# A change to a kernel

A Trainium2 kernel in Tile. Each change is traced through the code before it is run; then its result is given, and at the end why.

## The inputs

From the reference program:

~~~python
D_MODEL = 1024
BATCH = 1
SEQ = 256
DEPTH = 2
MIX_WIDTH = D_MODEL
CONV_WIDTH = MIX_WIDTH // 2
CONV_GROUPS = 4
CONV_WIN = 31
DN_WIDTH = MIX_WIDTH - CONV_WIDTH
DN_HEADS = 4
DN_HEAD_DIM = DN_WIDTH // DN_HEADS
SHORT_CONV = 4
CHUNK = 64
D_FF_DENSE = 2816
N_EXPERTS = 8
TOP_K = 2
D_FF_EXPERT = 3584
N_DENSE = (DEPTH + 1) // 2
N_MOE = DEPTH // 2
DEEPNORM_ALPHA = (2 * DEPTH) ** 0.25
DEEPNORM_BETA = (8 * DEPTH) ** -0.25
LN_EPS = 1e-5
RMS_EPS = 1e-6
L2_EPS = 1e-6
IN_SIZES = (CONV_WIDTH, CONV_WIDTH, DN_WIDTH, DN_WIDTH, DN_WIDTH, DN_WIDTH, DN_HEADS, DN_HEADS)
IN_COLS = sum(IN_SIZES)
IN_SPLITS = tuple(int(s) for s in np.cumsum(IN_SIZES)[:-1])
kernel_name = "hybrid_conformer_deltanet_deepnorm_moe"
_drawn_inputs = setup_inputs
def setup_inputs(seed: int = 0) -> dict:
    key = jax.random.key(seed)
    ks = jax.random.split(key, 24)
    f32 = jnp.float32
    nrm = lambda k, shape, scale: jax.random.normal(k, shape, f32) * scale
    dt = jnp.exp(jax.random.uniform(ks[8], (DEPTH, DN_HEADS), f32, np.log(1e-3), np.log(1e-1)))
    return {
        "x": nrm(ks[0], (BATCH, SEQ, D_MODEL), 1.0),
        "w_in": nrm(ks[1], (DEPTH, D_MODEL, IN_COLS), D_MODEL ** -0.5),
        "conv_dw_w": nrm(ks[2], (DEPTH, CONV_WIN, CONV_WIDTH), CONV_WIN ** -0.5),
        "conv_dw_b": nrm(ks[3], (DEPTH, CONV_WIDTH), 0.02),
        "conv_ln_g": 1.0 + nrm(ks[4], (DEPTH, CONV_WIDTH), 0.02),
        "conv_ln_b": nrm(ks[5], (DEPTH, CONV_WIDTH), 0.02),
        "short_conv_w": nrm(ks[6], (DEPTH, SHORT_CONV, 3 * DN_WIDTH), SHORT_CONV ** -0.5),
        "a_log": jnp.log(jax.random.uniform(ks[7], (DEPTH, DN_HEADS), f32, 1.0, 16.0)),
        "dt_bias": dt + jnp.log(-jnp.expm1(-dt)),
        "out_norm_g": 1.0 + nrm(ks[9], (DEPTH, DN_HEAD_DIM), 0.02),
        "w_out": nrm(ks[10], (DEPTH, MIX_WIDTH, D_MODEL), MIX_WIDTH ** -0.5 * DEEPNORM_BETA),
        "ln_mix_g": 1.0 + nrm(ks[11], (DEPTH, D_MODEL), 0.02),
        "ln_mix_b": nrm(ks[12], (DEPTH, D_MODEL), 0.02),
        "ffn_w_gate": nrm(ks[13], (N_DENSE, D_MODEL, D_FF_DENSE), D_MODEL ** -0.5),
        "ffn_w_up": nrm(ks[14], (N_DENSE, D_MODEL, D_FF_DENSE), D_MODEL ** -0.5),
        "ffn_w_down": nrm(ks[15], (N_DENSE, D_FF_DENSE, D_MODEL), D_FF_DENSE ** -0.5 * DEEPNORM_BETA),
        "router_w": nrm(ks[16], (N_MOE, D_MODEL, N_EXPERTS), D_MODEL ** -0.5),
        "moe_w_gate": nrm(ks[17], (N_MOE, N_EXPERTS, D_MODEL, D_FF_EXPERT), D_MODEL ** -0.5),
        "moe_w_up": nrm(ks[18], (N_MOE, N_EXPERTS, D_MODEL, D_FF_EXPERT), D_MODEL ** -0.5),
        "moe_w_down": nrm(ks[19], (N_MOE, N_EXPERTS, D_FF_EXPERT, D_MODEL), D_FF_EXPERT ** -0.5 * DEEPNORM_BETA),
        "ln_ffn_g": 1.0 + nrm(ks[20], (DEPTH, D_MODEL), 0.02),
        "ln_ffn_b": nrm(ks[21], (DEPTH, D_MODEL), 0.02),
    }
def setup_inputs(seed=0):
    import zlib
    import numpy as np
    out = dict(_drawn_inputs(seed))
    spreads = {}
    factors = {'conv_dw_b': 4.045, 'conv_ln_g': 5.105, 'conv_ln_b': 5.693, 'out_norm_g': 8.0}
    for name, (base, spread) in spreads.items():
        noise = np.random.default_rng([zlib.crc32(name.encode()), seed]).standard_normal(out[name].shape)
        drawn = base * np.exp(spread * noise) if base else spread * noise
        out[name] = __import__('jax').numpy.asarray(drawn.astype(out[name].dtype))
    for name, factor in factors.items():
        out[name] = (out[name] * factor).astype(out[name].dtype)
    return out
~~~

## The kernel

This version passes the check below. Parts that the changes do not touch are left out, as marked.

~~~python
from contextlib import ExitStack
import concourse.bass as bass
import concourse.tile as tile
from concourse import mybir
from concourse._compat import with_exitstack
F32 = mybir.dt.float32
F32R = mybir.dt.float32r
BF16 = mybir.dt.bfloat16
I32 = mybir.dt.int32
U32 = mybir.dt.uint32
AF = mybir.ActivationFunctionType
OP = mybir.AluOpType
PSUM = bass.MemoryType.PSUM
P = 128
T = 256
D = 1024
KD = 8
NH = 4
CT = 4
CW = 31
NE = 8
FF = 2816
# ... lines 23 to 31 stand in the diff
HL_BUFS = 4
C_ID, C_TRIU, C_STRIU, C_IOTA, C_NEGA, C_NEGL, C_MASK = 0, 128, 256, 384, 512, 640, 768
C_B16 = C_MASK + 128 * len(LEVELS)
C_M16, C_EYE4, C_N = C_B16 + 128, C_B16 + 256, C_B16 + 384
S_DWW, S_DWB, S_LNG, S_LNB, S_SCW, S_ALOG, S_DTB = 0, 124, 128, 132, 136, 184, 188
S_N = 192
@with_exitstack
def tile_hybrid_trunk(ctx: ExitStack, tc: tile.TileContext, A: dict, out: bass.AP, stop=None):
    nc = tc.nc
    pe, act, dve, pool = nc.tensor, nc.scalar, nc.vector, nc.gpsimd
    const = ctx.enter_context(tc.tile_pool(name="const", bufs=1))
    stream = ctx.enter_context(tc.tile_pool(name="stream", bufs=2))
# ... lines 44 to 60 stand in the diff
    maskb = const.tile([P, len(LEVELS) + 3, P], BF16, name="maskb")
    dve.tensor_copy(maskb, cst[:, C_MASK:].rearrange("p (a c) -> p a c", c=P))
    mask = [maskb[:, i] for i in range(len(LEVELS))]
    b16, m16, eye4 = [maskb[:, len(LEVELS) + i] for i in range(3)]
    ident_a = const.tile([P, P], F32, name="ident_a")
    dve.tensor_scalar(ident_a, ident, ALPHA, None, op0=OP.mult)
# ... lines 67 to 70 left out
    eps6 = const.tile([P, 1], F32, name="eps6")
    dve.memset(eps6, 1e-6)
    identb = const.tile([P, P], BF16, name="identb")
    dve.tensor_copy(identb, ident)
    negm = const.tile([P, 2, NH, P], BF16, name="negm")
    for i, c in enumerate((C_NEGA, C_NEGL)):
# ... lines 77 to 85 stand in the diff
        dve.tensor_copy(h, src)
        dve.tensor_tensor(l, src, h.bitcast(F32), op=OP.subtract)
        return h, l
    wlh, wll = split_small("wlog", wlog[:, 0:2], [P, 2, KD, 32])
    rwt = const.tile([P, KD, NE], F32, name="rwt")
    dve.tensor_copy(rwt, wlog[:, 2, :, 0:NE])
    dwh = const.tile([P, 2, CT * CW], F32, name="dwh")
    dve.tensor_scalar(dwh, small[:, :, S_DWW:S_DWW + CT * CW], 0.5, None, op0=OP.mult)
    nega = const.tile([P, 2, NH], F32, name="nega")
    act.activation(nega, small[:, :, S_ALOG:S_ALOG + NH], AF.Exp)
    dve.tensor_scalar(nega, nega, -1.0, None, op0=OP.mult)
# ... lines 97 to 102 stand in the diff
            raw = stream.tile([P, 2048], F32, name="raw", bufs=RAW_BUFS)
# ... lines 104 to 109 stand in the diff
        act.activation(hi, src, AF.Copy)
        eng.tensor_tensor(low, src, hi.bitcast(F32), op=OP.subtract)
        return hi, low
    def halves(ap, eng):
        raw = load_w(ap)
        for i in range(2):
            yield i, *split_half(raw, i, eng)
    def rsqrt(v, n, tag):
# ... lines 118 to 120 left out
        dve.tensor_scalar(y.bitcast(I32), t.bitcast(I32), -1.0, float(0x5F3759DF), op0=OP.mult, op1=OP.add)
        for _ in range(3):
            dve.tensor_tensor(t, y, y, op=OP.mult)
            dve.scalar_tensor_tensor(t, t, -0.5, v, op0=OP.mult, op1=OP.mult)
            dve.scalar_tensor_tensor(y, t, 1.5, y, op0=OP.add, op1=OP.mult)
# ... lines 126 to 130 left out
    def load_gb(g, b, l, own=None):
        if own is None:
            t = stream.tile([P, 2, D], F32, name="lngb", tag="raw", bufs=RAW_BUFS)
        else:
            t = own.tile([P, 2, D], F32, name="lngb", tag="xTh")
        for i, s in enumerate((g, b)):
            nc.sync.dma_start(t[:, i], bass.AP(tensor=s.tensor, offset=s.offset + l * D, ap=[[0, P], [1, D]]))
        return t
    def residual(tb, rs):
        for n in range(2):
            pe.matmul(rs[n], ident_a, xs[:, tb, n * 512:(n + 1) * 512], start=True, stop=False, skip_group_check=True)
    def token_ln(tb, rs, gb, psum, last=None, split=True):
        st = tiny.tile([P, 2, 6], F32, name="ln_st")
        for n in range(2):
            dve.bn_stats(st[:, n], rs[n])
        mv = tiny.tile([P, 2], F32, name="ln_mv")
        dve.bn_aggr(mv, st)
        v = tiny.tile([P, 1], F32, name="ln_v")
        dve.tensor_scalar(v, mv[:, 1:2], 1e-5, None, op0=OP.add)
        rstd = rsqrt(v, 1, "1")
        for hf in range(2):
            hs = slice(hf * 512, (hf + 1) * 512)
# ... lines 153 to 158 left out
            for k in range(4):
                pe.transpose(pt[:, k], xs[:, tb, (hf * 4 + k) * P:(hf * 4 + k + 1) * P], ident)
            dst = (slice(None), slice(hf * 4, hf * 4 + 4), slice(tb * P, tb * P + P))
            if not split:
                if hf:
                    dve.tensor_copy(hold["xTf"][dst], pt)
                else:
                    act.activation(hold["xTf"][dst], pt, AF.Copy)
                continue
            act.activation(xTh[dst], pt, AF.Copy)
            dve.tensor_tensor(xTl[dst], pt, xTh[dst].bitcast(F32), op=OP.subtract)
    def rowlogits(pl_, psum, wh, wl, name):
        pl = psum.tile([32, T], F32, name="sm")
        for k in range(KD):
            prod3(pl, wh[:, k], wl[:, k], xTh[:, k], xTl[:, k], k == 0, k == KD - 1)
        ls = pl_.tile([32, T], F32, name=name + "_ls")
        dve.tensor_copy(ls, pl)
        pt = psum.tile([P, 2, 32], F32, name="sm")
        for tb in range(2):
            pe.transpose(pt[:, tb], ls[:, tb * P:(tb + 1) * P], ident[:32, :32])
# ... lines 179 to 181 left out
    def mixer(l):
        with ExitStack() as late, tc.tile_pool(name="mixps", bufs=1, space=PSUM) as psum_:
# ... lines 184 to 186 left out
            class mx:
                @staticmethod
                def tile(shape, dt, name, tag=None, bufs=1):
                    tag = tag or name
                    return (mb if tag in ("Lm", "kT", "vT", "cv", "cp", "cvar") else ma).tile(shape, dt, name=name, tag=tag, bufs=bufs)
            class PS:
                @staticmethod
                def tile(shape, dt, name):
                    name = {"tr": "sm"}.get(name, name)
                    return psum_.tile(shape, dt, name=name, bufs={"mm": 2, "sm": 4, "ca": 2}[name])
            psum = PS
            sm_ = small[:, l]
            NI = 2 * NH
            def bc(m, n=NI):
# ... lines 201 to 207 stand in the diff
                            prod3(pp[:, m], hi[:, c], lo[:, c], xTh[:, k], xTl[:, k], k == 0 and m == 0, k == KD - 1)
                return pp
            hp = mx.tile([P, CT, T + CW - 1], F32, name="hp")
            dve.memset(hp[:, :, 0:CW - 1], 0.0)
            def glu(half, g):
                pg = inproj(g)
                sg = mx.tile([P, 2, T], F32, name="sg", tag="scacc", bufs=2)
                act.activation(sg, pg, AF.Tanh, scale=0.5)
                pv = inproj(g + 1)
                dve.scalar_tensor_tensor(hp[:, 2 * half:2 * half + 2, CW - 1:], sg, 1.0, pv, op0=OP.add, op1=OP.mult)
            def shortconv(g, base, dst):
                for half in range(2):
                    acc = mx.tile([P, 2, T], F32, name="scacc", bufs=2)
                    pp = inproj(g + half)
                    for m in range(2):
                        c = 2 * half + m
                        w = sm_[:, S_SCW + 4 * (base + c):S_SCW + 4 * (base + c) + 4]
                        act.activation(acc[:, m], pp[:, m], AF.Copy, scale=w[:, 3:4])
                        for s in (1, 2, 3):
                            dve.scalar_tensor_tensor(acc[:, m, s:], pp[:, m, :T - s], w[:, 3 - s:4 - s], acc[:, m, s:],
                                                     op0=OP.mult, op1=OP.add)
                    act.activation(dst[:, 2 * half:2 * half + 2], acc, AF.Silu)
            def logit_chain():
                lg = rowlogits(mx, psum, wlh[:, l], wll[:, l], "lg")
                eb = mx.tile([P, 2, NH], F32, name="eb")
                ab = mx.tile([P, 2, NH], F32, name="ab")
                ax = mx.tile([P, 2, NH], F32, name="ax")
                ea = mx.tile([P, 2, NH], F32, name="ea")
                act.activation(eb, lg[:, :, 0:NH], AF.Exp, scale=-1.0)
                dve.tensor_tensor(ab, lg[:, :, NH:2 * NH], sm_[:, None, S_DTB:S_DTB + NH].to_broadcast([P, 2, NH]), op=OP.add)
                dve.scalar_tensor_tensor(ax, ab, -1.0, ab, op0=OP.mult, op1=OP.max)
                act.activation(ea, ax, AF.Exp, scale=-1.0)
                uu = mx.tile([P, 2, 2, NH], F32, name="uu")
                dve.tensor_scalar(uu[:, 0], eb, 1.0, None, op0=OP.add)
                dve.tensor_scalar(uu[:, 1], ea, 1.0, None, op0=OP.add)
                lu = mx.tile([P, 2, 2, NH], F32, name="lu")
                act.activation(lu, uu, AF.Ln)
                ru = mx.tile([P, 2, 2, NH], F32, name="ru")
                dve.reciprocal(ru, uu)
                cr = mx.tile([P, 2, NH], F32, name="cr")
                dve.scalar_tensor_tensor(cr, uu[:, 1], -1.0, ea, op0=OP.add, op1=OP.subtract)
                dve.tensor_tensor(cr, cr, ru[:, 1], op=OP.mult)
                sp = mx.tile([P, 2, NH], F32, name="sp")
                dve.scalar_tensor_tensor(sp, ab, 0.0, lu[:, 1], op0=OP.max, op1=OP.add)
                dve.tensor_tensor(sp, sp, cr, op=OP.subtract)
                gg = mx.tile([P, 2, NH], F32, name="gg")
                dve.tensor_tensor(gg, sp, nega[:, l][:, None, :].to_broadcast([P, 2, NH]), op=OP.mult)
                pgc = psum.tile([P, 2, 2, NH], F32, name="sm")
                pe.matmul(pgc[:, 0], triu, gg, start=True, stop=True)
                pe.matmul(pgc[:, 1], ones, gg, start=True, stop=True)
                gc = mx.tile([P, 2, 2, NH], F32, name="gc")
                dve.tensor_copy(gc, pgc)
                return ru[:, 0], lu[:, 0], gc[:, 0], gc[:, 1]
# ... lines 261 to 290 stand in the diff
                for h in range(NH):
                    pe.matmul(pd[:, h], col[:, tb, h:h + 1].to_broadcast([P, P]), ident, start=False, stop=(h == NH - 1))
                dec = mx.tile([P, NH, P], F32, name="dec", bufs=2)
# ... lines 294 to 358 stand in the diff
                dec = decay(tb, 0, gcum, bA)
                pk = psum.tile([P, NH, P], F32, name="sm")
                for h in range(NH):
                    pe.matmul(pk[:, h], kT[:, h, ts], qT[:, h, ts], start=True, stop=True)
                dve.tensor_tensor(attnT[:, tb], dec, pk, op=OP.mult)
            peg = psum.tile([P, NH, P], F32, name="sm")
            for h in range(NH):
                pe.transpose(peg[:, h], gcum[:, 1, h:h + 1].to_broadcast([P, P]), ident)
            qg = mx.tile([P, NH, P], F32, name="qg")
            act.activation(qg, peg, AF.Exp)
            pool.tensor_tensor(qg, qT[:, :, P:], qg, op=OP.mult)
            bK = mx.tile([P, NH], F32, name="bK")
            dve.tensor_tensor(bK, bA[:, 0], glast[:, 0], op=OP.add)
# ... lines 372 to 374 left out
            act.activation(sB, bL[:, 1], AF.Exp)
            dve.tensor_scalar(sB, sB, -1.0, None, op0=OP.mult)
            ssq = mx.tile([P, 2, NH], F32, name="ssq")
            junk2 = mx.tile([P, NH, P], F32, name="junk2", tag="dec", bufs=2)
            for tb in range(2):
                pt = psum.tile([P, NH, P], F32, name="sm")
                for h in range(NH):
                    pe.transpose(pt[:, h], qT[:, h, tb * P:(tb + 1) * P], ident)
                    act.activation(junk2[:, h], pt[:, h], AF.Square, accum_out=ssq[:, tb, h:h + 1])
            dve.tensor_scalar(ssq, ssq, P * 1e-6, P * 1e-12, op0=OP.mult, op1=OP.add)
            vb = mx.tile([P, 2, NH, P], F32, name="vb")
            kd = mx.tile([P, NH, P], F32, name="kd")
            for tb in range(2):
                pt = psum.tile([P, NH, P], F32, name="sm")
                for h in range(NH):
                    pe.transpose(pt[:, h], vT[:, h, tb * P:(tb + 1) * P], ident)
                dve.tensor_tensor(vb[:, tb], pt, beta[:, tb][:, :, None].to_broadcast([P, NH, P]), op=OP.mult)
            pt = psum.tile([P, NH, P], F32, name="sm")
            for h in range(NH):
                pe.transpose(pt[:, h], kT[:, h, 0:P], ident)
            dve.tensor_tensor(kd, pt, sK[:, :, None].to_broadcast([P, NH, P]), op=OP.mult)
            yTh, yTl = [[mx.tile([P, CT, T], F32R, name=n, tag=t, bufs=2 if t == "Lm" else 1) for t in ts]
                        for n, ts in (("yTh", ("Lm", "kT")), ("yTl", ("Lm", "vT")))]
            zg = mx.tile([P, 2, NH, P], F32, name="zg", tag="qT")
            def gate_out(tb, po):
                oss = mx.tile([P, NH], F32, name="oss", bufs=2)
                oq = mx.tile([P, NH, P], F32, name="oq", tag="dec", bufs=2)
                for h in range(NH):
                    act.activation(oq[:, h], po[:, h], AF.Square, accum_out=oss[:, h:h + 1])
                dve.scalar_tensor_tensor(oss, oss, 1.0 / P, ssq[:, tb], op0=OP.mult, op1=OP.add)
                fac = rsqrt(oss, NH, "4")
                o = mx.tile([P, NH, P], F32, name="o", tag="dec", bufs=2)
                pt = psum.tile([P, NH, P], F32, name="sm")
                for h in range(NH):
                    dve.scalar_tensor_tensor(o[:, h], po[:, h], fac[:, h:h + 1], zg[:, tb, h], op0=OP.mult, op1=OP.mult)
                    pe.transpose(pt[:, h], o[:, h], ident)
                dst = (slice(None), slice(None), slice(tb * P, (tb + 1) * P))
                act.activation(yTh[1][dst], pt, AF.Copy)
                dve.tensor_tensor(yTl[1][dst], pt, yTh[1][dst].bitcast(F32), op=OP.subtract)
            u = mx.tile([P, 2, NH, P], F32, name="u", tag="Dm")
            SX = mx.tile([P, 2, NH, P], F32, name="SX", tag="X")
            S1, X2 = SX[:, 0], SX[:, 1]
            pu = psum.tile([P, NH, P], F32, name="sm")
            for h in range(NH):
                pe.matmul(pu[:, h], Em[:, h], vb[:, 0, h], start=True, stop=True)
            act.activation(u[:, 0], pu, AF.Copy)
            pS = psum.tile([P, NH, P], F32, name="sm")
            for h in range(NH):
                pe.matmul(pS[:, h], kd[:, h], u[:, 0, h], start=True, stop=True)
            act.activation(S1, pS, AF.Copy)
            px = psum.tile([P, NH, P], F32, name="sm")
            for h in range(NH):
                pe.matmul(px[:, h], kT[:, h, P:], S1[:, h], start=True, stop=True)
            for h in range(NH):
                dve.scalar_tensor_tensor(X2[:, h], px[:, h], sB[:, h:h + 1], vb[:, 1, h], op0=OP.mult, op1=OP.add)
            pu = psum.tile([P, NH, P], F32, name="sm")
            for h in range(NH):
                pe.matmul(pu[:, h], Em[:, NH + h], X2[:, h], start=True, stop=True)
# ... lines 433 to 439 stand in the diff
                            ts = slice(tb * P, (tb + 1) * P)
                            prod3(pz[tb].rearrange("p h c -> p (h c)"), xTh[:, k, ts], xTl[:, k, ts], hi[:, c], lo[:, c],
                                  k == 0, k == KD - 1)
            for tb in range(2):
                act.activation(zg[:, tb], pz[tb], AF.Silu)
                pool.tensor_tensor(zg[:, tb], zg[:, tb], ong[:, l][:, None, :].to_broadcast([P, NH, P]), op=OP.mult)
            po0 = psum.tile([P, NH, P], F32, name="sm")
# ... lines 447 to 449 left out
            po1 = psum.tile([P, NH, P], F32, name="sm")
            for h in range(NH):
                pe.matmul(po1[:, h], qg[:, h], S1[:, h], start=True, stop=False)
                pe.matmul(po1[:, h], attnT[:, 1, h], u[:, 1, h], start=False, stop=True)
            gate_out(1, po1)
            cv = mx.tile([P, CT, T], F32, name="cv")
            cp = mx.tile([P, CT, T], F32, name="cp")
# ... lines 457 to 474 stand in the diff
            pm = psum.tile([P, T], F32, name="sm")
            for c in range(CT):
                pe.matmul(pm, onesm, cv[:, c], start=(c == 0), stop=(c == CT - 1))
            dve.tensor_tensor(cv, cv, pm[:, None, :].to_broadcast([P, CT, T]), op=OP.subtract)
            csq = mx.tile([P, CT, T], F32, name="csq", tag="cp")
            act.activation(csq, cv, AF.Square)
            pvv = psum.tile([P, 2], F32, name="sm")
# ... lines 482 to 485 left out
            dve.tensor_scalar(cvar, pvv, 1e-5, None, op0=OP.add)
            crs = rsqrt(cvar, 2, "2")
            prb = psum.tile([P, T], F32, name="sm")
            for tb in range(2):
                pe.transpose(prb[:, tb * P:(tb + 1) * P], crs[:, tb:tb + 1].to_broadcast([P, P]), ident)
            dve.tensor_tensor(cv, cv, prb[:, None, :].to_broadcast([P, CT, T]), op=OP.mult)
            for c in range(CT):
                act.activation(cv[:, c], cv[:, c], AF.Silu, scale=sm_[:, S_LNG + c:S_LNG + c + 1],
                               bias=sm_[:, S_LNB + c:S_LNB + c + 1])
            act.activation(yTh[0], cv, AF.Copy)
            dve.tensor_tensor(yTl[0], cv, yTh[0].bitcast(F32), op=OP.subtract)
            early.close()
            if l:
                hold["extra"] = ctx.enter_context(tc.tile_pool(name="pre", bufs=1))
            py = [psum.tile([P, 512], F32, name=n) for n in ("mm", "mm", "ca", "ca")]
            for tb in range(2):
                residual(tb, py[2 * tb:2 * tb + 2])
            def oproj(k, hi, lo, tb, n):
                yk = (1 - k // CT) if DN_FIRST else k // CT
                ts, c = slice(tb * P, (tb + 1) * P), slice(n * 512, (n + 1) * 512)
# ... lines 506 to 512 stand in the diff
                    for tb in range(2):
                        for n in range(2):
                            oproj(2 * g + hf, hi, lo, tb, n)
            gb = load_gb(A["ln_mix_g"], A["ln_mix_b"], l)
            if l:
                hold["xTf"] = acts.tile([P, KD, T], F32, name="xTf", tag="xTh")
            for tb in range(2):
                for n in range(2):
                    for k, hi, lo in tail:
                        oproj(k, hi, lo, tb, n)
                token_ln(tb, py[2 * tb:2 * tb + 2], gb, psum, split=l == 0)
    def ffn(l):
        with tc.tile_pool(name="ffn", bufs=2) as fx, tc.tile_pool(name="ffnps", bufs=1, space=PSUM) as psum_:
            class PS:
                @staticmethod
                def tile(shape, dt, name):
                    return psum_.tile(shape, dt, name=name, bufs={"gu": 3, "y": 4, "tr": 1}[name])
            psum = PS
            NF = FF // P
            py = [psum.tile([P, 512], F32, name="y") for _ in range(4)]
            for tb in range(2):
                residual(tb, py[2 * tb:2 * tb + 2])
# ... lines 535 to 541 stand in the diff
                            prod3(pp[:, m], hi[:, c], lo[:, c], xTh[:, k], xTl[:, k], k == 0 and m == 0, k == KD - 1)
                sg = fx.tile([P, T], F32, name="sg")
                act.activation(sg, pp[:, 0], AF.Silu)
                dve.tensor_tensor(sg, sg, pp[:, 1], op=OP.mult)
                if f % 2 == 0:
                    hT["h"] = fx.tile([P, 2, T], F32R, name="hTh")
                    hT["l"] = fx.tile([P, 2, T], F32R, name="hTl")
                h, lo_ = hT["h"][:, f % 2], hT["l"][:, f % 2]
                act.activation(h, sg, AF.Copy)
                pool.tensor_tensor(lo_, sg, h.bitcast(F32), op=OP.subtract)
                return hT["h"], hT["l"]
            def down(kk, hi, lo, h, lo_, tb, n, last):
                ts, c = slice(tb * P, (tb + 1) * P), slice(n * 512, (n + 1) * 512)
                prod3(py[2 * tb + n], h[:, kk, ts], lo_[:, kk, ts], hi[:, c], lo[:, c], False, last)
            NG = NF // 2
            hs = []
            for g in range(NG):
# ... lines 559 to 569 stand in the diff
                    for i, t in enumerate(tail):
                        down(*t, tb, n, i == 3)
                token_ln(tb, py[2 * tb:2 * tb + 2], gb, psum)
    def moe(l):
        with tc.tile_pool(name="moe", bufs=1) as ex, tc.tile_pool(name="moeps", bufs=1, space=PSUM) as psum_:
            class PS:
                @staticmethod
                def tile(shape, dt, name):
                    return psum_.tile(shape, dt, name=name, bufs={"gu": 4, "y": 2, "sm": 2}[name])
            psum = PS
            xTf = hold["xTf"]
            lg = psum.tile([P, 2, NE], F32, name="sm")
            pp = psum.tile([P, 3, NE], F32, name="sm")
# ... lines 583 to 588 left out
            for tb in range(2):
# ... lines 590 to 594 left out
                for j in range(2):
                    dve.tensor_tensor(sel2[:, j, tb], iota[:, 0:NE], ixf[:, tb, j:j + 1].to_broadcast([P, NE]), op=OP.is_equal)
                dve.tensor_tensor(sel[:, tb], sel2[:, 0, tb], sel2[:, 1, tb], op=OP.add)
# ... lines 598 to 600 left out
                dve.tensor_scalar(posm[:, tb], sel[:, tb], -1e4, 1e4, op0=OP.mult, op1=OP.add)
                dve.tensor_tensor(posm[:, tb], posm[:, tb], pp[:, tb], op=OP.add)
# ... lines 603 to 608 left out
            def gates():
                dve.tensor_tensor(dv, mx8[:, :, 1], mx8[:, :, 0], op=OP.subtract)
# ... lines 611 to 621 left out
            acc = acts.tile([P, 2, D], F32, name="macc", tag="xTl")
            dve.tensor_scalar(acc, xs, ALPHA, None, op0=OP.mult)
            def onehot(e, base):
                pm = ex.tile([P, 2, P], F32, name="pm", bufs=2)
                for tb in range(2):
                    if base:
                        dve.tensor_scalar(pm[:, tb], iota, float(base), posm[:, tb, e:e + 1], op0=OP.add, op1=OP.is_equal)
# ... lines 629 to 631 left out
            def combine(e, pm, ysl):
                pt = psum.tile([P, 2, P], F32, name="sm")
                for tb in range(2):
                    pe.transpose(pt[:, tb], pm[:, tb], ident)
                pmT = ex.tile([P, 2, P], F32, name="pmT", bufs=2)
                dve.tensor_copy(pmT, pt)
                for tb in range(2):
                    for n in range(2):
                        pc = psum.tile([P, 512], F32, name="sm")
                        ns = slice(n * 512, (n + 1) * 512)
                        pe.matmul(pc, pmT[:, tb], ysl[:, ns], start=True, stop=True)
                        dve.scalar_tensor_tensor(acc[:, tb, ns], pc, comb[:, tb, e:e + 1], acc[:, tb, ns], op0=OP.mult, op1=OP.add)
            def dispatch(e):
# ... lines 645 to 647 left out
                for hf in range(2):
                    pt = psum.tile([P, 4, P], F32, name="sm")
                    for tb in range(2):
                        for k in range(4):
                            pe.matmul(pt[:, k], xs[:, tb, (hf * 4 + k) * P:(hf * 4 + k + 1) * P], pm[:, tb],
                                      start=(tb == 0 and k == 0), stop=(tb == 1), skip_group_check=True)
                    s = slice(hf * 4, hf * 4 + 4)
                    act.activation(xh[:, s], pt, AF.Copy)
                    dve.tensor_tensor(xl[:, s], pt, xh[:, s].bitcast(F32), op=OP.subtract)
                return pm, xh, xl
            NJ = FE // 512
            def gateup(e, j, xh, xl, between):
                pg = psum.tile([P, 512], F32, name="gu")
                pu = psum.tile([P, 512], F32, name="gu")
                for kh in range(2):
# ... lines 663 to 669 stand in the diff
                h = ex.tile([P, 512], F32, name="h", bufs=2)
                act.activation(h, pg, AF.Silu)
                dve.tensor_tensor(h, h, pu, op=OP.mult)
                return h
            def turn(h):
                pt = psum.tile([P, 4, P], F32, name="sm")
                for k in range(4):
                    pe.transpose(pt[:, k], h[:, k * P:(k + 1) * P], ident)
                hh = ex.tile([P, 4, P], F32R, name="hh", bufs=2)
                hl = ex.tile([P, 4, P], F32R, name="hl", bufs=2)
                act.activation(hh, pt, AF.Copy)
                dve.tensor_tensor(hl, pt, hh.bitcast(F32), op=OP.subtract)
# ... lines 682 to 688 stand in the diff
                                  j == 0 and kh == 0 and kk == 0, j == NJ - 1 and kh == 1 and kk == 1)
            def finish(e, pm, py):
                ysl = ex.tile([P, D], F32, name="ysl", bufs=1)
                for n in range(2):
                    act.activation(ysl[:, n * 512:(n + 1) * 512], py[n], AF.Copy)
# ... lines 694 to 701 left out
            def do_down():
                e, j, hh, hl = pend
                if j == 0:
                    ys[e] = [psum.tile([P, 512], F32, name="y") for _ in range(2)]
# ... lines 706 to 717 left out
            gb = load_gb(A["ln_ffn_g"], A["ln_ffn_b"], l, acts)
            del hold["extra"]
            rv = nc.values_load(cnti[0:1, 0:1], min_val=0, max_val=T)
            with tc.If(rv > P):
                for e in range(NE):
                    pm = onehot(e, P)
                    xe = ex.tile([P, KD, P], F32, name="xef", tag="xeh", bufs=2)
                    for hf in range(2):
                        pt = psum.tile([P, 4, P], F32, name="sm")
                        for k in range(4):
                            for tb in range(2):
                                pe.matmul(pt[:, k], xs[:, tb, (hf * 4 + k) * P:(hf * 4 + k + 1) * P], pm[:, tb], start=(tb == 0), stop=(tb == 1))
                        act.activation(xe[:, hf * 4:hf * 4 + 4], pt, AF.Copy)
                    py = [psum.tile([P, 512], F32, name="y") for _ in range(2)]
                    for j in range(NJ):
                        pg = psum.tile([P, 512], F32, name="gu")
                        pu = psum.tile([P, 512], F32, name="gu")
                        for kh in range(2):
                            for w, pp in (("mg", pg), ("mu", pu)):
                                raw = load_w(A[w][e, j, kh])
# ... lines 738 to 743 left out
                        pt = psum.tile([P, 4, P], F32, name="sm")
# ... lines 745 to 748 left out
                        for kh in range(2):
                            raw = load_w(A["md"][e, j, kh])
# ... lines 751 to 759 left out
        for tb in range(2):
# ... lines 761 to 771 left out
def layout(inputs):
# ... lines 773 to 776 left out
    A = {}
# ... lines 778 to 796 left out
        A[n] = c(g[s][0].reshape(NE, 2, 4, P, FE // 512, 512).transpose(0, 4, 1, 3, 2, 5).reshape(NE, FE // 512, 2, P, 2048))
    A["md"] = c(g["moe_w_down"][0].reshape(NE, FE // 512, 2, 2, P, D).transpose(0, 1, 2, 4, 3, 5).reshape(NE, FE // 512, 2, P, 2048))
    sm = np.zeros((P, 2, S_N), np.float32)
# ... lines 800 to 808 left out
        A[n] = c(g[n])
    r = np.arange(P)
    p, f = r[:, None], r[None, :]
    cs = np.zeros((P, C_N), np.float32)
# ... lines 813 to 836 left out
~~~

## The check

Each version is built for the chip and then run in the instruction-level simulator with its race detector on. The run must end, and the outputs must be finite and agree with the reference within bounds. A version can fail by a data race, a semaphore race, a deadlock, NaN or inf, wrong values, a read of memory that it has not written, or a refusal by the build. The simulator fills memory that was never written with NaN and refuses most reads of bytes that still belong to an earlier tile. Tile gives a tile its slot at its first write; tiles of one tag take their slots in the order in which the code first writes them, while other ready work may be reordered; a deadlock over slots is found when the kernel is built. The race detector takes semaphore waits and drains, with what follows from them, as order. Queue order serves between TensorE's matmuls and transposes, except in the row-tile case below; on another engine it does not order a compute instruction's write after an earlier compute instruction's read, whatever the distance. It also counts as data races, when nothing orders them, two engines on one PSUM bank and 32-partition quadrant, reads included; two matmuls from different row tiles of one tiling mode into one bank and quadrant; and two Pool instructions in which different Q7 cores both read or both write the same 16 partitions, the cores being counted from each operand's start partition. A wait on an engine's compute instruction covers its earlier compute instructions. Most reads of SBUF or PSUM bytes last written under another tensor's name are refused, padding included.

## Change 1, to the kernel above

~~~diff
--- before.py
+++ after.py
@@ -23,9 +23,10 @@
 FE = 3584
 ALPHA = 4.0 ** 0.25
 LEVELS = (16, 32, 64)
-NPOOL = 12
-LO_DVE = (0, 1)
-C_FIRST = True
+NPOOL = ((12, 12), (12, 12))
+ORDER = (("c0", "log", "k", "kk", "inv", "q", "c1", "v"),) * 2
+GROUPS = {"c0": (0, 1), "c1": (2, 3), "k": (4, 5), "q": (6, 7), "v": (8, 9)}
+LO = ("DDPPPPPPPPPPPPPP", "DDPPPPPPPPPPPPPP")
 DN_FIRST = True
 RAW_BUFS = 7
 RAW2 = 5
@@ -44,17 +45,29 @@
     acts = ctx.enter_context(tc.tile_pool(name="acts", bufs=1))
     tiny = ctx.enter_context(tc.tile_pool(name="tiny", bufs=2))
     xT = stream.tile([P, KD, T], F32, name="xT", tag="raw", bufs=RAW_BUFS)
-    nc.sync.dma_start(xT, A["xt"])
+    for i in range(2):
+        nc.sync.dma_start(xT[:, 4 * i:4 * i + 4], A["xt"][:, 4 * i:4 * i + 4])
     cst = stream.tile([P, C_N], F32, name="cst", tag="raw", bufs=RAW_BUFS)
-    nc.scalar.dma_start(cst, A["cst"])
     small = const.tile([P, 2, S_N], F32, name="small")
-    nc.scalar.dma_start(small, A["small"])
     wlog = stream.tile([P, 3, KD, 32], F32, name="wlog", tag="raw", bufs=RAW_BUFS)
-    nc.scalar.dma_start(wlog, A["wlog"])
     xs = acts.tile([P, 2, D], F32, name="xs")
-    nc.scalar.dma_start(xs, A["x"])
     ong = const.tile([P, 2, P], F32, name="ong")
-    nc.scalar.dma_start(ong, bass.AP(tensor=A["on_g"].tensor, offset=A["on_g"].offset, ap=[[0, P], [P, 2], [1, P]]))
+    hold = {}
+    ahead = []
+    def fetch(g):
+        raw = stream.tile([P, 2048], F32, name="raw", bufs=RAW_BUFS)
+        nc.sync.dma_start(raw, A["win"][0, g])
+        ahead.append(raw)
+    groups = [i for s in ORDER[0] if s in GROUPS for i in GROUPS[s]]
+    fetch(groups[0])
+    nc.sync.dma_start(wlog, A["wlog"])
+    fetch(groups[1])
+    nc.sync.dma_start(small, A["small"])
+    nc.sync.dma_start(cst, A["cst"])
+    fetch(groups[2])
+    nc.sync.dma_start(ong, bass.AP(tensor=A["on_g"].tensor, offset=A["on_g"].offset, ap=[[0, P], [P, 2], [1, P]]))
+    fetch(groups[3])
+    nc.sync.dma_start(xs, A["x"])
     keep = const.tile([P, 4, P], F32, name="keep")
     dve.tensor_copy(keep, cst[:, 0:4 * P].rearrange("p (a c) -> p a c", a=4))
     ident, triu, striu, iota = [keep[:, i] for i in range(4)]
@@ -77,9 +90,10 @@
         dve.tensor_copy(negm[:, i], cst[:, c:c + P][:, None, :].to_broadcast([P, NH, P]))
     xTh = acts.tile([P, KD, T], F32R, name="xTh")
     xTl = acts.tile([P, KD, T], F32R, name="xTl")
-    hold = {}
-    act.activation(xTh, xT, AF.Copy)
-    dve.tensor_tensor(xTl, xT, xTh.bitcast(F32), op=OP.subtract)
+    for i in range(2):
+        s = slice(4 * i, 4 * i + 4)
+        act.activation(xTh[:, s], xT[:, s], AF.Copy)
+        dve.tensor_tensor(xTl[:, s], xT[:, s], xTh[:, s].bitcast(F32), op=OP.subtract)
     def split_small(name, src, shape):
         h = const.tile(shape, F32R, name=name + "h")
         l = const.tile(shape, F32R, name=name + "l")
@@ -97,6 +111,8 @@
     def load_w(ap):
         n = hold.get("count", 0)
         hold["count"] = n + 1
+        if n < len(ahead):
+            return ahead[n]
         if "extra" in hold and n % (RAW_BUFS + RAW2) >= RAW_BUFS:
             raw = hold["extra"].tile([P, 2048], F32, name="raw2", bufs=RAW2)
         else:
@@ -104,6 +120,7 @@
         nc.sync.dma_start(raw, ap)
         return raw
     def split_half(raw, i, eng):
+        eng = pool if eng == "P" or (eng == "M" and i) else dve
         hi = stream.tile([P, 1024], F32R, name="whi", bufs=HL_BUFS)
         low = stream.tile([P, 1024], F32R, name="wlo", bufs=HL_BUFS)
         src = raw[:, i * 1024:(i + 1) * 1024]
@@ -201,7 +218,7 @@
                 return m[:, None, :].to_broadcast([P, n, P])
             def inproj(g):
                 pp = psum.tile([P, 2, T], F32, name="mm")
-                for hf, hi, lo in halves(A["win"][l, g], dve if g in LO_DVE else pool):
+                for hf, hi, lo in halves(A["win"][l, g], LO[l][g]):
                     for m in range(2):
                         for kk in range(4):
                             k, c = 4 * hf + kk, slice(kk * 256 + m * P, kk * 256 + (m + 1) * P)
@@ -261,30 +278,14 @@
             kT = mx.tile([P, NH, T], F32, name="kT")
             qT = mx.tile([P, NH, T], F32, name="qT")
             vT = mx.tile([P, NH, T], F32, name="vT")
-            if C_FIRST:
-                glu(0, 0)
-            beta, lnu, gcum, glast = logit_chain()
-            shortconv(4, 4, kT)
             L = mx.tile([P, 2, NH, P], F32, name="L")
             ssk = mx.tile([P, 2, NH], F32, name="ssk")
-            junk = mx.tile([P, NH, P], F32, name="junk", tag="dec", bufs=2)
-            pks = []
-            for tb in range(2):
-                ts = slice(tb * P, (tb + 1) * P)
-                pk = psum.tile([P, NH, P], F32, name="sm")
-                for h in range(NH):
-                    pe.matmul(pk[:, h], kT[:, h, ts], kT[:, h, ts], start=True, stop=True)
-                    dve.scalar_tensor_tensor(junk[:, h], pk[:, h], 1.0, ident, op0=OP.mult, op1=OP.mult,
-                                             accum_out=ssk[:, tb, h:h + 1])
-                pks.append(pk)
             lrk = mx.tile([P, 2, NH], F32, name="lrk")
-            act.activation(lrk, ssk, AF.Ln, bias=eps6)
-            dve.tensor_scalar(lrk, lrk, -0.5, None, op0=OP.mult)
             bA = mx.tile([P, 2, NH], F32, name="bA")
-            dve.tensor_tensor(bA, lrk, gcum, op=OP.subtract)
             bL = mx.tile([P, 2, NH], F32, name="bL")
-            dve.tensor_tensor(bL, lrk, gcum, op=OP.add)
-            dve.tensor_tensor(bL, bL, lnu, op=OP.subtract)
+            Dm = mx.tile([P, NI, P], F32, name="Dm")
+            Em = mx.tile([P, NI, P], F32, name="Em")
+            Lf = L.rearrange("p a h c -> p (a h) c")
             def decay(tb, which, col, bias):
                 pd = psum.tile([P, NH, P], F32, name="sm")
                 pe.matmul(pd, identb, negm[:, which], start=True, stop=False)
@@ -294,65 +295,83 @@
                 for h in range(NH):
                     act.activation(dec[:, h], pd[:, h], AF.Exp, bias=bias[:, tb, h:h + 1])
                 return dec
-            for tb in range(2):
-                dve.tensor_tensor(L[:, tb], decay(tb, 1, bA, bL), pks[tb], op=OP.mult)
-            Lf = L.rearrange("p a h c -> p (a h) c")
-            Dm = mx.tile([P, NI, P], F32, name="Dm")
-            Em = mx.tile([P, NI, P], F32, name="Em")
-            Lx = mx.tile([P, NI, P], F32, name="X")
-            dve.tensor_tensor(Lx, Lf, bc(m16), op=OP.mult)
-            Lp = mx.tile([P, 16, NI], F32, name="Lp")
-            dve.tensor_reduce(Lp.rearrange("p j i -> p i j"), Lx.rearrange("p i (b j) -> p i j b", j=16),
-                              axis=mybir.AxisListType.X, op=OP.add)
-            Ld = mx.tile([P, 16, NI, 4], F32, name="Ld", tag="dec", bufs=2)
-            dve.tensor_copy(Ld, Lp[:, :, :, None].to_broadcast([P, 16, NI, 4]))
-            W = mx.tile([P, 16, 2, 16], F32, name="W", tag="dec", bufs=2)
-            dve.transpose(W.rearrange("p j b r -> p (j b r)"), Ld.rearrange("p j i x -> p (j i x)"))
-            Tt = mx.tile([P, 4, 2, 16], F32, name="Tt")
-            dve.tensor_copy(Tt, eye4.rearrange("p (n b r) -> p n b r", n=4, b=2))
-            tm = mx.tile([P, 4, 2, 16], F32, name="tm")
-            for r in range(15):
-                n = 15 - r
-                dve.tensor_tensor(tm[:, :, :, :n], W[:, r, :, r + 1:][:, None].to_broadcast([P, 4, 2, n]),
-                                  Tt[:, :, :, r:r + 1].to_broadcast([P, 4, 2, n]), op=OP.mult)
-                dve.tensor_tensor(Tt[:, :, :, r + 1:], Tt[:, :, :, r + 1:], tm[:, :, :, :n], op=OP.subtract)
-            Dt = mx.tile([P, 4, 32], F32, name="Dt")
-            dve.transpose(Dt.rearrange("p n x -> p (n x)"), Tt.rearrange("p n b r -> p (n b r)"))
-            Dp = mx.tile([P, NI, 16], F32, name="Dp")
-            dve.tensor_copy(Dp.rearrange("p i (x n) -> p (i x) n", n=4), Dt.rearrange("p n x -> p x n"))
-            dve.tensor_tensor(Dm.rearrange("p i (b n) -> p i b n", b=8), Dp[:, :, None, :].to_broadcast([P, NI, 8, 16]),
-                              b16.rearrange("p (b n) -> p b n", b=8)[:, None].to_broadcast([P, NI, 8, 16]), op=OP.mult)
-            for tb in range(2):
-                pt = psum.tile([P, NH, P], F32, name="sm")
-                for h in range(NH):
-                    pe.transpose(pt[:, h], Dm[:, tb * NH + h], ident)
-                act.activation(Em[:, tb * NH:(tb + 1) * NH], pt, AF.Copy)
-            for lev in range(3):
-                last = lev == 2
-                Lm = mx.tile([P, NI, P], F32, name="Lm", bufs=2)
-                pool.tensor_tensor(Lm, Lf, bc(mask[lev]), op=OP.mult)
-                X = mx.tile([P, NI, P], F32, name="X")
+            st = {}
+            def logits():
+                st["log"] = logit_chain()
+            def keys():
+                _, lnu, gcum, _ = st["log"]
+                junk = mx.tile([P, NH, P], F32, name="junk", tag="dec", bufs=2)
+                pks = []
                 for tb in range(2):
-                    hs = range(tb * NH, (tb + 1) * NH)
-                    hsl = slice(tb * NH, (tb + 1) * NH)
-                    px = psum.tile([P, NH, P], F32, name="sm")
-                    for i in hs:
-                        pe.matmul(px[:, i % NH], Lm[:, i], Em[:, i], start=True, stop=True)
-                    dve.tensor_tensor(X[:, hsl], bc(ident, NH), px, op=OP.subtract)
-                    pe_ = psum.tile([P, NH, P], F32, name="sm")
-                    for i in hs:
-                        pe.matmul(pe_[:, i % NH], Dm[:, i], X[:, i], start=True, stop=True)
-                    act.activation(Em[:, hsl], pe_, AF.Copy)
-                    if not last:
-                        pd = psum.tile([P, NH, P], F32, name="sm")
+                    ts = slice(tb * P, (tb + 1) * P)
+                    pk = psum.tile([P, NH, P], F32, name="sm")
+                    for h in range(NH):
+                        pe.matmul(pk[:, h], kT[:, h, ts], kT[:, h, ts], start=True, stop=True)
+                        dve.scalar_tensor_tensor(junk[:, h], pk[:, h], 1.0, ident, op0=OP.mult, op1=OP.mult,
+                                                 accum_out=ssk[:, tb, h:h + 1])
+                    pks.append(pk)
+                act.activation(lrk, ssk, AF.Ln, bias=eps6)
+                dve.tensor_scalar(lrk, lrk, -0.5, None, op0=OP.mult)
+                dve.tensor_tensor(bA, lrk, gcum, op=OP.subtract)
+                dve.tensor_tensor(bL, lrk, gcum, op=OP.add)
+                dve.tensor_tensor(bL, bL, lnu, op=OP.subtract)
+                for tb in range(2):
+                    dve.tensor_tensor(L[:, tb], decay(tb, 1, bA, bL), pks[tb], op=OP.mult)
+            def inverse():
+                Lx = mx.tile([P, NI, P], F32, name="X")
+                dve.tensor_tensor(Lx, Lf, bc(m16), op=OP.mult)
+                Lp = mx.tile([P, 16, NI], F32, name="Lp")
+                dve.tensor_reduce(Lp.rearrange("p j i -> p i j"), Lx.rearrange("p i (b j) -> p i j b", j=16),
+                                  axis=mybir.AxisListType.X, op=OP.add)
+                Ld = mx.tile([P, 16, NI, 4], F32, name="Ld", tag="dec", bufs=2)
+                dve.tensor_copy(Ld, Lp[:, :, :, None].to_broadcast([P, 16, NI, 4]))
+                W = mx.tile([P, 16, 2, 16], F32, name="W", tag="dec", bufs=2)
+                dve.transpose(W.rearrange("p j b r -> p (j b r)"), Ld.rearrange("p j i x -> p (j i x)"))
+                Tt = mx.tile([P, 4, 2, 16], F32, name="Tt")
+                dve.tensor_copy(Tt, eye4.rearrange("p (n b r) -> p n b r", n=4, b=2))
+                tm = mx.tile([P, 4, 2, 16], F32, name="tm")
+                for r in range(15):
+                    n = 15 - r
+                    dve.tensor_tensor(tm[:, :, :, :n], W[:, r, :, r + 1:][:, None].to_broadcast([P, 4, 2, n]),
+                                      Tt[:, :, :, r:r + 1].to_broadcast([P, 4, 2, n]), op=OP.mult)
+                    dve.tensor_tensor(Tt[:, :, :, r + 1:], Tt[:, :, :, r + 1:], tm[:, :, :, :n], op=OP.subtract)
+                Dt = mx.tile([P, 4, 32], F32, name="Dt")
+                dve.transpose(Dt.rearrange("p n x -> p (n x)"), Tt.rearrange("p n b r -> p (n b r)"))
+                Dp = mx.tile([P, NI, 16], F32, name="Dp")
+                dve.tensor_copy(Dp.rearrange("p i (x n) -> p (i x) n", n=4), Dt.rearrange("p n x -> p x n"))
+                dve.tensor_tensor(Dm.rearrange("p i (b n) -> p i b n", b=8), Dp[:, :, None, :].to_broadcast([P, NI, 8, 16]),
+                                  b16.rearrange("p (b n) -> p b n", b=8)[:, None].to_broadcast([P, NI, 8, 16]), op=OP.mult)
+                for tb in range(2):
+                    pt = psum.tile([P, NH, P], F32, name="sm")
+                    for h in range(NH):
+                        pe.transpose(pt[:, h], Dm[:, tb * NH + h], ident)
+                    act.activation(Em[:, tb * NH:(tb + 1) * NH], pt, AF.Copy)
+                for lev in range(3):
+                    last = lev == 2
+                    Lm = mx.tile([P, NI, P], F32, name="Lm", bufs=2)
+                    pool.tensor_tensor(Lm, Lf, bc(mask[lev]), op=OP.mult)
+                    X = mx.tile([P, NI, P], F32, name="X")
+                    for tb in range(2):
+                        hs = range(tb * NH, (tb + 1) * NH)
+                        hsl = slice(tb * NH, (tb + 1) * NH)
+                        px = psum.tile([P, NH, P], F32, name="sm")
                         for i in hs:
-                            pe.matmul(pd[:, i % NH], X[:, i], Dm[:, i], start=True, stop=True)
-                        act.activation(Dm[:, hsl], pd, AF.Copy)
-            if not C_FIRST:
-                glu(0, 0)
-            shortconv(6, 0, qT)
-            glu(1, 2)
-            shortconv(8, 8, vT)
+                            pe.matmul(px[:, i % NH], Lm[:, i], Em[:, i], start=True, stop=True)
+                        dve.tensor_tensor(X[:, hsl], bc(ident, NH), px, op=OP.subtract)
+                        pe_ = psum.tile([P, NH, P], F32, name="sm")
+                        for i in hs:
+                            pe.matmul(pe_[:, i % NH], Dm[:, i], X[:, i], start=True, stop=True)
+                        act.activation(Em[:, hsl], pe_, AF.Copy)
+                        if not last:
+                            pd = psum.tile([P, NH, P], F32, name="sm")
+                            for i in hs:
+                                pe.matmul(pd[:, i % NH], X[:, i], Dm[:, i], start=True, stop=True)
+                            act.activation(Dm[:, hsl], pd, AF.Copy)
+            todo = {"c0": lambda: glu(0, 0), "c1": lambda: glu(1, 2), "k": lambda: shortconv(4, 4, kT), "q": lambda: shortconv(6, 0, qT),
+                    "v": lambda: shortconv(8, 8, vT), "log": logits, "kk": keys, "inv": inverse}
+            for step in ORDER[l]:
+                todo[step]()
+            beta, lnu, gcum, glast = st["log"]
             attnT = mx.tile([P, 2, NH, P], F32, name="attnT", tag="L")
             for tb in range(2):
                 ts = slice(tb * P, (tb + 1) * P)
@@ -433,7 +452,7 @@
             act.activation(u[:, 1], pu, AF.Copy)
             pz = [psum.tile([P, NH, P], F32, name="mm") for _ in range(2)]
             for g in range(2):
-                for hf, hi, lo in halves(A["win"][l, 10 + g], pool):
+                for hf, hi, lo in halves(A["win"][l, 10 + g], LO[l][10 + g]):
                     for kk in range(2):
                         k, c = 4 * g + 2 * hf + kk, slice(kk * 512, (kk + 1) * 512)
                         for tb in range(2):
@@ -457,18 +476,19 @@
             for half in range(2):
                 ca = psum.tile([P, 2, T], F32, name="ca")
                 cs = slice(2 * half, 2 * half + 2)
-                for j in range(CW - NPOOL, CW):
-                    pr = cp[:, cs] if j == CW - NPOOL else mx.tile([P, 2, T], F32, name="pr", bufs=2)
+                NP = NPOOL[l][half]
+                for j in range(CW - NP, CW):
+                    pr = cp[:, cs] if j == CW - NP else mx.tile([P, 2, T], F32, name="pr", bufs=2)
                     for m in range(2):
                         c = 2 * half + m
                         act.activation(pr[:, m], hp[:, c, j:j + T], AF.Copy, scale=dwh[:, l, c * CW + j:c * CW + j + 1])
-                    if j > CW - NPOOL:
+                    if j > CW - NP:
                         pool.tensor_tensor(cp[:, cs], cp[:, cs], pr, op=OP.add)
                 for m in range(2):
                     c = 2 * half + m
                     dve.tensor_scalar(ca[:, m], hp[:, c, 0:T], dwh[:, l, c * CW:c * CW + 1], sm_[:, S_DWB + c:S_DWB + c + 1],
                                       op0=OP.mult, op1=OP.add)
-                    for j in range(1, CW - NPOOL):
+                    for j in range(1, CW - NP):
                         dve.scalar_tensor_tensor(ca[:, m], hp[:, c, j:j + T], dwh[:, l, c * CW + j:c * CW + j + 1], ca[:, m],
                                                  op0=OP.mult, op1=OP.add)
                 dve.tensor_tensor(cv[:, cs], ca, cp[:, cs], op=OP.add)
@@ -506,7 +526,7 @@
                 prod3(py[2 * tb + n], yTh[yk][:, k % CT, ts], yTl[yk][:, k % CT, ts], hi[:, c], lo[:, c], False, k == KD - 1)
             tail = []
             for g in range(4):
-                for hf, hi, lo in halves(A["wout"][l, g], pool):
+                for hf, hi, lo in halves(A["wout"][l, g], LO[l][12 + g]):
                     if g >= 2:
                         tail.append((2 * g + hf, hi, lo))
                         continue
@@ -535,7 +555,7 @@
             hT = {}
             def gateup(f):
                 pp = psum.tile([P, 2, T], F32, name="gu")
-                for hf, hi, lo in halves(A["fgu"][f], dve):
+                for hf, hi, lo in halves(A["fgu"][f], "D" if f else "P"):
                     for m in range(2):
                         for kk in range(4):
                             k, c = 4 * hf + kk, slice(kk * 256 + m * P, kk * 256 + (m + 1) * P)
@@ -559,11 +579,11 @@
                 gateup(2 * g)
                 hs.append(gateup(2 * g + 1))
                 if 1 <= g < NG - 1:
-                    for kk, hi, lo in halves(A["fdn"][g - 1], dve):
+                    for kk, hi, lo in halves(A["fdn"][g - 1], "D"):
                         for tb in range(2):
                             for n in range(2):
                                 down(kk, hi, lo, *hs[g - 1], tb, n, False)
-            tail = [(kk, hi, lo, *hs[g]) for g in (NG - 2, NG - 1) for kk, hi, lo in halves(A["fdn"][g], dve)]
+            tail = [(kk, hi, lo, *hs[g]) for g in (NG - 2, NG - 1) for kk, hi, lo in halves(A["fdn"][g], "D")]
             gb = load_gb(A["ln_ffn_g"], A["ln_ffn_b"], l)
             for tb in range(2):
                 for n in range(2):
@@ -663,7 +683,7 @@
                     if kh:
                         between()
                     for w, pp in (("mg", pg), ("mu", pu)):
-                        for hf, hi, lo in halves(A[w][e, j, kh], dve):
+                        for hf, hi, lo in halves(A[w][e, j, kh], "D" if e or j or kh else "P"):
                             for kk in range(2):
                                 k, c = kh * 4 + hf * 2 + kk, slice(kk * 512, (kk + 1) * 512)
                                 prod3(pp, xh[:, k], xl[:, k], hi[:, c], lo[:, c], k == 0, k == KD - 1)
@@ -682,7 +702,7 @@
                 return hh, hl
             def down(e, j, hh, hl, py):
                 for kh in range(2):
-                    for kk, hi, lo in halves(A["md"][e, j, kh], dve):
+                    for kk, hi, lo in halves(A["md"][e, j, kh], "D"):
                         for n in range(2):
                             c = slice(n * 512, (n + 1) * 512)
                             prod3(py[n], hh[:, kh * 2 + kk], hl[:, kh * 2 + kk], hi[:, c], lo[:, c],
~~~

### Trace

1. Hunks in order.
- Constants: `NPOOL` becomes a table, `ORDER`, `GROUPS` and `LO` appear, `LO_DVE` and `C_FIRST` go.
- Input loads: all on `nc.sync`, `xT` in two halves, four weight tiles fetched early. Tag `raw`, 7 slots.
- `xTh`/`xTl` are made in two halves, and `hold` moves up.
- `load_w` hands out `ahead[n]` for n < 4.
- `split_half` maps a letter to an engine.
- `inproj` passes `LO[l][g]`.
- The mixer: straight code becomes `logits`, `keys` and `inverse`, called through `todo`. Tags `dec`, `X`, `Lm`, `L`, `sm`.
- z projection: `LO[l][10 + g]`. Convolution: `NP` per layer and half. Output projection: `LO[l][12 + g]`.
- FFN and MoE: letters, with the first group's low part on Pool.

2. Do the early `raw` tiles fit the slots? First writes in code order: `xT` (1), `fetch(groups[0])` (2), `wlog` (3), `fetch(groups[1])` (4), `cst` (5), `fetch(groups[2])` (6), `fetch(groups[3])` (7). `cst` is created before the fetches, but its slot comes at its first write. Seven tiles meet `RAW_BUFS = 7`, so no DMA in the prologue waits for a slot. The second `xT` half writes a tile that already has one. The largest tile is 2048 fp32 = 8192 bytes, also the size of `xT`; `cst` has C_N = 1152 + 384 = 1536 columns. The slot size does not grow.

3. Can the eighth `raw` tile block the queue for ever? It is the load with n = 4, group 6 of `shortconv(6, 0, qT)`. It needs one release. `xT` is read only by the two `act.activation(xTh[:, s], xT[:, s], AF.Copy)` and the two subtractions, which need only the `xT` DMAs. `cst` is read by the constant copies and `wlog` by the small splits and the `rwt` copy. None of these depends on a later load. Later loads free up as `whi`/`wlo` are made from them, and `inproj` consumes those in load order. No cycle forms.

4. Does each prefetched tile hold the group that asks for it? `groups` walks `ORDER[0]`: c0 gives 0, 1; log is not in `GROUPS`; k gives 4, 5. So `ahead` holds groups 0, 1, 4, 5. The first printed consumer is `mixer(0)`: `glu(0, 0)` calls `inproj(0)` and `inproj(1)`, counts 0 and 1; `logits` loads no weights, since `rowlogits` reads `wlh` and `wll`; `shortconv(4, 4, kT)` calls `inproj(4)`, `inproj(5)`, counts 2 and 3. `halves` is a generator, but its `load_w(ap)` runs at the first iteration of each `for`, in that order. Count 4 falls through to the DMA with group 6. At layer 1 the count is far above 4, so `A["win"][0, g]` cannot be handed to layer 1. The count still rises on each call, so the `raw2` choice keeps its phase. The call sites of `mixer`, `ffn` and `moe` are left out; a `load_w` call ahead of `mixer(0)` is not visible.

5. Are the split `xT` reads covered? i = 0 loads planes 0..3, i = 1 planes 4..7, from `A["xt"][:, 4 * i:4 * i + 4]`. The old DMA matched a `[P, KD, T]` tile with `A["xt"]`, which fits a 3-D array; its layout line is left out. The halves s = 0:4 and 4:8 write all eight planes of `xTh` and `xTl`, the only ones `prod3` reads. Two DMAs on one queue are not ordered among themselves, as the Trainium skill's "DMA: Bandwidth & Descriptors" page says, but their bytes are disjoint and each reader waits on completion, which Tile generates.

6. Do `small`, `ong`, `xs` get read before being written? Their DMAs stand ahead of `keep`, `dwh`, `nega`, the `ong` multiply and `residual` in code, so the dependencies are recorded. Plain copies without a cast may issue from sync.

7. Is `LO` long enough, and is each letter understood? Each string has two D and fourteen P, 16 characters. Indices used are 0..9, 10..11 and 12..15. Groups 0 and 1 give DVE, the rest Pool, as `dve if g in LO_DVE else pool` and the plain `pool` did. In `split_half`, "P" gives `pool` and "D" gives `dve`. Every printed call of `halves` now passes a letter. Lines 738 to 743 and 751 to 759 are left out; were they to pass an engine object, the comparison would yield `dve`, still a legal engine.

8. Is the new Pool work legal? FFN f = 0 and MoE e = j = kh = 0 run `eng.tensor_tensor(low, src, hi.bitcast(F32), op=OP.subtract)` on Pool. `src`, `hi` and `low` are all stream tiles in SBUF, none in PSUM. All start at partition 0, so each Q7 core keeps its own 16 partitions, and the ISA form is the one `inproj` uses for P. In FFN, Pool also computes `hTl` from `sg`, which follows f = 0's matmuls, which need the `low` issued earlier on that queue; there is no reverse wait. MoE's later subtractions move to DVE and wait by semaphore on `wlo` slots.

9. Does the mixer order change? `ORDER[l]` runs c0, log, k, kk, inv, q, c1, v for both layers. The old text with `C_FIRST = True` ran glu(0,0), logits, k, keys, inverse, q, glu(1,2), v. Same sequence. `sm` tiles: the two `pks` stay live over two `pd` from `decay`, four in all against bufs 4; each `pd` is freed by its Exps. `dec`: `junk`, then two `dec`, then `Ld`, `W`, each released by accesses already issued.

10. Are names still bound? `keys` takes `lnu, gcum` from `st["log"]`, set by step log before kk. `decay`, `Lf`, `Dm`, `Em`, `ssk`, `lrk`, `bA`, `bL` are bound before the `todo` loop. `Dm` and `Em` are created earlier than before, yet get their slots at first write: `Dm` in `inverse` through the b16 product, `Em` from the transposes. `Lf` is a view of `L`, written for tb = 0 and 1 in `keys` before `inverse` reads it. After the loop `beta, lnu, gcum, glast = st["log"]` restores the outer names. Printed later code uses no `X`, `pks`, `Lp` or `hs` of the nested functions; lines 372 to 374 and 447 to 449 are unseen.

11. Convolution trips: NP = 12 for every layer and half. j = 19 writes `cp[:, cs]`; j = 20, a middle 25 and the last, 30, go through `pr` and add; DVE covers 0..18. All 31 taps are covered once.

12. Weighing. No race, no unwritten read and no slot cycle was found; values are computed by the same formulas. The riskiest new access is the prefetched tile read by count, closed by `groups` following `ORDER[0]` and by `if n < len(ahead)`. What remains open lies in lines left out. The forecast is a pass.

Verdict before the run: it passes the check (chance of passing: 92 in 100).

### Result

The version passed the check.

## Why change 1 passed

A near version read memory that it had not written, or went out of bounds:

~~~text
RuntimeError: Attempt to read data for sbuf tensor cst_70 (id: 7) accessed memory that's uninitialized
~~~

From that version to this one:

~~~diff
--- before.py
+++ after.py
@@ -26,4 +26,5 @@
 NPOOL = ((12, 12), (12, 12))
 ORDER = (("c0", "log", "k", "kk", "inv", "q", "c1", "v"),) * 2
+GROUPS = {"c0": (0, 1), "c1": (2, 3), "k": (4, 5), "q": (6, 7), "v": (8, 9)}
 LO = ("DDPPPPPPPPPPPPPP", "DDPPPPPPPPPPPPPP")
 DN_FIRST = True
@@ -52,6 +53,20 @@
     xs = acts.tile([P, 2, D], F32, name="xs")
     ong = const.tile([P, 2, P], F32, name="ong")
-    hold = {"later": {1: [(wlog, A["wlog"])], 2: [(small, A["small"]), (cst, A["cst"])],
-                      6: [(ong, bass.AP(tensor=A["on_g"].tensor, offset=A["on_g"].offset, ap=[[0, P], [P, 2], [1, P]])), (xs, A["x"])]}}
+    hold = {}
+    ahead = []
+    def fetch(g):
+        raw = stream.tile([P, 2048], F32, name="raw", bufs=RAW_BUFS)
+        nc.sync.dma_start(raw, A["win"][0, g])
+        ahead.append(raw)
+    groups = [i for s in ORDER[0] if s in GROUPS for i in GROUPS[s]]
+    fetch(groups[0])
+    nc.sync.dma_start(wlog, A["wlog"])
+    fetch(groups[1])
+    nc.sync.dma_start(small, A["small"])
+    nc.sync.dma_start(cst, A["cst"])
+    fetch(groups[2])
+    nc.sync.dma_start(ong, bass.AP(tensor=A["on_g"].tensor, offset=A["on_g"].offset, ap=[[0, P], [P, 2], [1, P]]))
+    fetch(groups[3])
+    nc.sync.dma_start(xs, A["x"])
     keep = const.tile([P, 4, P], F32, name="keep")
     dve.tensor_copy(keep, cst[:, 0:4 * P].rearrange("p (a c) -> p a c", a=4))
@@ -97,6 +112,6 @@
         n = hold.get("count", 0)
         hold["count"] = n + 1
-        for dst, src in hold["later"].pop(n, ()):
-            nc.sync.dma_start(dst, src)
+        if n < len(ahead):
+            return ahead[n]
         if "extra" in hold and n % (RAW_BUFS + RAW2) >= RAW_BUFS:
             raw = hold["extra"].tile([P, 2048], F32, name="raw2", bufs=RAW2)
~~~

The place most easily broken is the prologue, where constant tiles are read long before any weight group is used. `dve.tensor_copy(keep, cst[:, 0:4 * P]...)` follows the loads directly. In the passing version `nc.sync.dma_start(cst, A["cst"])` stands before it in the code, so Tile records a write before the read and makes the copy wait.

The near version put that load into `hold["later"]`, key 2, and issued it only in `load_w` through `hold["later"].pop(n, ())`. `load_w` is first called from the projections, after the constant copies were traced. The `keep` copy then had no earlier write to depend on, and the run reported uninitialized data in `cst_70`. The message names the tensor and not the reader; `keep` is the likely one, being its first reader in the code. `wlog` (key 1) and `small` (key 2) were postponed past prologue readers in the same way; no run shows their failure.

The rule comes from the code and the message, with Tile tracking dependencies in code order: a load written after its reader cannot feed it.

The prefetch replaces the postponement: `fetch` mixes weight loads between constant loads while all stay ahead of `keep`. `if n < len(ahead)` hands out groups 0, 1, 4, 5 in the order `mixer(0)` asks. Seven `raw` tiles meet seven slots.

On a chip. No chip run of this version is shown, and a pass in the simulator leaves that open.

The trace in hindsight. The forecast was right. Step 6 decided it: the DMAs "stand ahead of `keep`, `dwh`, `nega`". Its question named `small`, `ong` and `xs`, though; `cst`, the tensor of the near failure, is covered only through the word `keep`, and the last step ranked the prefetch count as riskier. Steps 2 and 4 recount correctly: seven tiles, 1536 columns, groups 0, 1, 4, 5.

Step 8 is false in "MoE's later subtractions move to DVE": they were on DVE before, by `halves(A[w][e, j, kh], dve)`; only the first group moves, to Pool.

Steps 4, 5, 7 and 10 left doubts on omitted lines: an earlier `load_w`, the `A["xt"]` layout, engine arguments, reused names. The pass shows that none breaks this check.

To carry over. When input loads are reordered or postponed in a Tile kernel, find each loaded tile's first reader in code order, one-time constant copies included, and check that the load is traced before it. A load moved into a helper that is first called after that reader does not meet that.
